# A change to a kernel

A Trainium2 kernel in raw Bass. Each change is traced through the code before it is run; then its result is given, and at the end why.

## The inputs

From the reference program:

~~~python
D_MODEL = 1024
BATCH = 1
SEQ = 128
DEPTH = 1
DEC_BATCH = 1
DEC_SEQ = 512
PAST_LEN = 256
GRID_W = 64
D_ATTN = D_MODEL // 2
HEAD_DIM = 64
N_HEADS_A = D_ATTN // HEAD_DIM
WIN_ROWS = 8
WIN_COLS = 16
D_POOL = D_MODEL // 4
POOL_WINDOWS = (2, 4, 8, 16)
POOL_GROUP_DIM = D_POOL // len(POOL_WINDOWS)
D_CONV = D_MODEL // 4
CONV_WIDTH = 31
D_MIX = D_ATTN + D_POOL + D_CONV
D_IN = 3 * D_ATTN + D_POOL + 2 * D_CONV
N_EXPERTS = 16
N_GROUPS = 4
EXPERTS_PER_GROUP = N_EXPERTS // N_GROUPS
TOP_K = 2
D_FF = 512
EPS = 1e-6
kernel_name = "hybrid_natten_pool_conformer_moe_diffusion_step"
_drawn_inputs = setup_inputs
def setup_inputs(seed: int = 0) -> dict:
    key = jax.random.key(seed)
    ks = jax.random.split(key, 32)
    def nrm(k, shape, s):
        return jax.random.normal(k, shape, jnp.float32) * s
    return {
        "x_prompt": nrm(ks[0], (BATCH, SEQ, D_MODEL), 1.0),
        "x_sample": nrm(ks[1], (DEC_BATCH, DEC_SEQ, D_MODEL), 1.0),
        "cache_k": nrm(ks[2], (DEC_BATCH, DEPTH, PAST_LEN, N_HEADS_A, HEAD_DIM), 1.0),
        "cache_v": nrm(ks[3], (DEC_BATCH, DEPTH, PAST_LEN, N_HEADS_A, HEAD_DIM), 1.0),
        "c": nrm(ks[4], (DEC_BATCH, D_MODEL), 1.0),
        "c_ctx": nrm(ks[5], (D_MODEL,), 1.0),
        "w_ada": nrm(ks[6], (DEPTH, D_MODEL, 6 * D_MODEL), 0.5 * D_MODEL ** -0.5),
        "b_ada": nrm(ks[7], (DEPTH, 6 * D_MODEL), 0.02),
        "norm1_g": 1.0 + nrm(ks[8], (DEPTH, D_MODEL), 0.1),
        "norm2_g": 1.0 + nrm(ks[9], (DEPTH, D_MODEL), 0.1),
        "w_in": nrm(ks[10], (DEPTH, D_MODEL, D_IN), D_MODEL ** -0.5),
        "w_out": nrm(ks[11], (DEPTH, D_MIX, D_MODEL), D_MIX ** -0.5),
        "rpb": nrm(ks[12], (DEPTH, N_HEADS_A, 2 * WIN_ROWS - 1, 2 * WIN_COLS - 1), 0.1),
        "pool_w": nrm(ks[13], (DEPTH, len(POOL_WINDOWS), POOL_GROUP_DIM, POOL_GROUP_DIM), POOL_GROUP_DIM ** -0.5),
        "pool_scale": 1.0 + nrm(ks[14], (DEPTH, D_POOL), 0.1),
        "conv_w": nrm(ks[15], (DEPTH, CONV_WIDTH, D_CONV), CONV_WIDTH ** -0.5),
        "conv_b": nrm(ks[16], (DEPTH, D_CONV), 0.02),
        "conv_ln_g": 1.0 + nrm(ks[17], (DEPTH, D_CONV), 0.1),
        "conv_ln_b": nrm(ks[18], (DEPTH, D_CONV), 0.02),
        "conv_pw_w": nrm(ks[19], (DEPTH, D_CONV, D_CONV), D_CONV ** -0.5),
        "conv_pw_b": nrm(ks[20], (DEPTH, D_CONV), 0.02),
        "w_router": nrm(ks[21], (D_MODEL, N_EXPERTS), D_MODEL ** -0.5),
        "b_router": nrm(ks[22], (N_EXPERTS,), 0.01),
        "moe_w_gate": nrm(ks[23], (DEPTH, N_EXPERTS, D_MODEL, D_FF), D_MODEL ** -0.5),
        "moe_w_up": nrm(ks[24], (DEPTH, N_EXPERTS, D_MODEL, D_FF), D_MODEL ** -0.5),
        "moe_w_down": nrm(ks[25], (DEPTH, N_EXPERTS, D_FF, D_MODEL), D_FF ** -0.5),
        "final_g": 1.0 + nrm(ks[26], (D_MODEL,), 0.1),
    }
def setup_inputs(seed=0):
    import zlib
    import numpy as np
    out = dict(_drawn_inputs(seed))
    spreads = {}
    factors = {'cache_k': 3.01,
     'rpb': 8.0,
     'pool_scale': 2.688,
     'conv_b': 6.061,
     'conv_ln_g': 2.879,
     'conv_ln_b': 6.258,
     'conv_pw_b': 8.0}
    for name, (base, spread) in spreads.items():
        noise = np.random.default_rng([zlib.crc32(name.encode()), seed]).standard_normal(out[name].shape)
        drawn = base * np.exp(spread * noise) if base else spread * noise
        out[name] = __import__('jax').numpy.asarray(drawn.astype(out[name].dtype))
    for name, factor in factors.items():
        out[name] = (out[name] * factor).astype(out[name].dtype)
    return out
~~~

## The kernel

This version passes the check below. Parts that the changes do not touch are left out, as marked.

~~~python
from contextlib import ExitStack
import numpy as np
import concourse.bass as bass
from concourse import mybir
from concourse.alu_op_type import AluOpType as ALU
ACT = mybir.ActivationFunctionType
F32 = mybir.dt.float32
U32 = mybir.dt.uint32
I32 = mybir.dt.int32
AX = mybir.AxisListType
P = 128
D = 1024
KD = D // P
NCTX = 128
NLAT = 512
NTOK = NLAT + NCTX
TT = NTOK // P
ROWS, COLS = 8, 64
G, GC = 8, 8
H, DH = 8, 64
DA = H * DH
PAST = 256
WR, WC = 8, 16
NE, NG, EPG = 16, 4, 4
DFF = 512
FC = DFF // P
TAPS = 31
HALO = TAPS // 2
EPS = 1e-6
NEG = -1e30
PADP = 8
LP = NLAT + 2 * PADP + NCTX + 2 * PADP
LC = NLAT + 2 * HALO + NCTX + 2 * HALO
# ... lines 34 to 40 stand in the diff
def held(c):
    return P if c > 96 else 96 if c > 64 else 64
def most_overflow():
    left, n = 2 * NTOK, 0
    for least in sorted(c + 1 + EXTRA * (p == WIDE) for p, c in enumerate(CAP)) + [P] * (2 * NTOK // P):
        if left < least:
            return n
        left, n = left - least, n + 1
MAXOV = most_overflow()
MAXOV += MAXOV % 2
NT = NE + MAXOV + 2
MORE = NE + MAXOV
BIG = MORE + 1
WTILE = VISIT.index(WIDE)
FIRST = 2
RING = 6
CW = [("ident", P), ("tri", P), ("ones", P), ("iota", P), ("tok", TT), ("tie", 16),
      ("edge", 32), ("invw", 2), ("mask", 3 * 256), ("thr", 8), ("fold", 16), ("caps", NE - 2)]
CO, _o = {}, 0
for _n, _w in CW:
    CO[_n] = (_o, _o + _w)
# ... lines 62 to 75 left out
def shape_constants():
# ... lines 77 to 80 left out
    put("ident", np.eye(P))
# ... lines 82 to 98 left out
    put("caps", np.array([c + EXTRA * (q == WIDE) for q, c in enumerate(CAP)][2:])[None, :])
# ... lines 100 to 103 left out
    for v, t in enumerate((0, 1, 3)):
# ... lines 105 to 155 left out
NTH = {key: n for n, (key, _) in enumerate(PLAN)}
# ... lines 157 to 164 left out
TURN = {key: sum(1 for k, w in TAKEN[:n + 1] if w == who) for n, (key, who) in enumerate(TAKEN)}
# ... lines 166 to 171 left out
LOADNO = {key: n for n, (key, _) in enumerate(LOADS)}
# ... lines 173 to 176 left out
def build(nc, t):
    ctx = ExitStack()
    def sb(name, shape, dt=F32):
        return ctx.enter_context(nc.sbuf_tensor(name, shape, dt))
    def sem(name):
        return ctx.enter_context(nc.semaphore(name))
    bank = [ctx.enter_context(nc.psum_tensor(f"bank{i}", [P, 512], F32)) for i in range(8)]
# ... lines 184 to 187 left out
    rc = sb("rc", [P, KD * NTOK])
# ... lines 189 to 211 left out
    ident = K("ident")
# ... lines 213 to 230 left out
    odd = rb[:, 0:12288].rearrange("p (q n) -> p q n", q=3)
    bc2 = rb[:, 12288:14336].rearrange("p (b n) -> p b n", b=2)
    h2 = rb[:, 14336:16384].rearrange("p (b n) -> p b n", b=2)
    rowhot = rb[:, 12288:12288 + 10 * P].rearrange("p (b n) -> p b n", b=10)
    tilehot = rb[:, 13568:13568 + 10 * NT].rearrange("p (b n) -> p b n", b=10)
    firsthot = rb[:, 14100:14110].rearrange("p (a e) -> p a e", e=2)
    before = rb[:, 13568 + 10 * NT:13568 + 10 * NT + (TT + 1) * NE]
    up, s1, s2 = (rc[:, i * 2 * LP:(i + 1) * 2 * LP].rearrange("p (m n) -> p m n", m=2) for i in range(3))
    mT = rc[:, :].rearrange("p (k n) -> p k n", k=KD)
    xn = re[:, 0:2048].rearrange("p (b n) -> p b n", b=2)
    junk = re[:, 2048:3072]
    junk2 = ra[:, 4096:5120]
    e0, e1, e2, e3 = 2 * LC, 2 * LC + 2 * NTOK, 2 * LC + 2 * NTOK + 2 * NACC, 2 * LC + 4 * NTOK + 2 * NACC
    yc = re[:, 0:e0].rearrange("p (m n) -> p m n", m=2)
    sg = re[:, e0:e1].rearrange("p (m n) -> p m n", m=2)
    acc = re[:, e1:e2].rearrange("p (m n) -> p m n", m=2)
    df = re[:, e2:e3].rearrange("p (m n) -> p m n", m=2)
    rs = re[:, 0:NTOK]
    mrow = re[0:48, 5312:5440]
    vrow, cwrow, rprow = re[:, 5000:5128], re[:, 5128:5256], re[:, 5256:5304]
# ... lines 251 to 256 stand in the diff
    wset = [[slots[:, s, :] for s in EVEN], [odd[:, q, :] for q in range(3)]]
    fy = slots[:, :, :].rearrange("p a b -> p (a b)")[:, 0:2 * TT * D].rearrange("p (c k n) -> p c k n", c=TT, k=2)
    xg2 = ra[0:EXTRA, 3072:4096]
    gs2, hidT2 = (ra[:, o:o + P].rearrange("p (f n) -> p f n", f=FC) for o in (4352, 4608))
    yo2 = ra[:, 4736:4992]
    diag = rb[:, 14336:14336 + 2 * TT * P].rearrange("p (k c n) -> p k c n", k=2, c=TT)
    picked = rb[:, 15616:15616 + NTOK]
    ylast = ra[:, 3072:4096]
    pa_, pb_ = ra[:, 4096:4416], ra[:, 4416:4736]
    rw = re[:, 5120:5440]
    S = {n: sem(n) for n in """cst_in rest_in w3_in vec_in cw_in small_in poolw_in cachek_in cachev_in rpb_in rpad_out rwin_out raw_in bc_in bc2_in
        psum_full evac_a evac_d cond_zero cond_ready ssq_ready ms_ready sqrt_ready xn_ready mod_ready h_ready h0_ready
# ... lines 269 to 275 stand in the diff
    w_slot = [sem(f"w_slot{i}") for i in range(3)]
    w_odd = [sem(f"w_odd{i}") for i in range(3)]
    x_in = [sem(f"x_in{i}") for i in range(TT)]
    h2_out = [sem(f"h2_out{i}") for i in range(2)]
    xg_in = [sem(f"xg_in{i}") for i in range(2)]
    y_out = [sem(f"y_out{i}") for i in range(2)]
    fy_in = [sem(f"fy_in{i}") for i in range(TT)]
    def chained(eng, name):
        n = [0]
        def link(ins):
            n[0] += 1
            ins.then_inc(S[name], 1)
            eng.wait_ge(S[name], n[0])
        return link
    def filled(eng, *key):
        eng.wait_ge(S["psum_full"], NTH[key] + 1)
        return bank[BANK[key]]
    def emptied(eng, *key):
        eng.wait_ge(S["evac_a" if WHO[key] == "A" else "evac_d"], TURN[key])
    def group(ap):
        return ap.rearrange("p (r g c) -> p g c r", r=ROWS, g=G)
# ... lines 297 to 302 left out
    def ge(eng, s, n):
        if not (isinstance(n, int) and n <= 0):
            eng.wait_ge(S[s] if isinstance(s, str) else s, n)
    def over_tiles(eng, body, over_body=None):
        for n in range(NE):
            body(n // 2, n % 2)
        eng.wait_ge(S["oi_ready"], 1)
        more = eng.value_load(oi[0:1, 0:1], min_val=0, max_val=MAXOV)
        for b in range(2):
            with eng.If(more > b):
                (over_body or body)(NE // 2, b)
        with eng.If(more > 2):
            with eng.Fori(NE // 2 + 1, NE // 2 + MAXOV // 2) as i:
                for b in range(2):
                    with eng.If(more > i * 2 + (b - NE)):
                        (over_body or body)(i, b)
                eng.nop()
    def turn(i, b):
        return 2 * i + b if isinstance(i, int) else NE
    def place(n):
        return VISIT[n] if n < NE else n
    def cap(n):
# ... lines 325 to 330 stand in the diff
        return 16 * sum(pieces(m) for m in range(b, min(n, NE), 2))
    def y_stored(i, b):
        if isinstance(i, int):
            return stored(b, 2 * i + b) + 16 * max(0, i - NE // 2)
        return i * 16 + (stored(b, NE) - 16 * (NE // 2))
    block = ctx.enter_context(nc.Block())
    @block.sync
    def _(sp):
        sp.dma_start(cst[:, 0:P], t["consts"][:, 0:P]).then_inc(S["cst_in"], 16)
        for n, (key, _) in enumerate(LOADS):
            for i in range(TT) if n == 0 else ():
                if i < 4:
                    sp.dma_start(x[:, i, :], t["x_sample"][0, i * P:(i + 1) * P]).then_inc(x_in[i], 16)
                else:
                    sp.dma_start(x[:, 4, :], t["x_prompt"][0]).then_inc(x_in[4], 16)
            if n == 3:
                sp.dma_start(cst[:, P:], t["consts"][:, P:]).then_inc(S["rest_in"], 16)
            if n == 6:
                sp.dma_start(pww[:, :, :], t["conv_pw_w"][0].rearrange("(k p) n -> p k n", p=P)).then_inc(S["small_in"], 16)
                sp.dma_start(wr, t["w_router"].rearrange("(k p) n -> p k n", p=P)).then_inc(S["small_in"], 16)
                sp.dma_start(br, t["b_router"].rearrange("(a n) -> a n", a=1).to_broadcast([P, NE])).then_inc(S["small_in"], 16)
# ... lines 352 to 364 left out
            if n == 13:
# ... lines 366 to 369 left out
                for c in (96, 64):
                    at_q = [q for q in range(NE) if held(CAP[q]) == c]
# ... lines 372 to 375 left out
            if key == ("in", 3):
                dst = slots[:, SLOT[n], :].rearrange("p (k n) -> p k n", k=KD)
                sp.dma_start(dst[:, 0:2], src[:, 0:2]).then_inc(S["w3_in"], 16)
                sp.dma_start(dst[:, 2:KD], src[:, 2:KD]).then_inc(w_slot[SLOT[n]], 16)
                continue
            sp.dma_start(slots[:, SLOT[n], 0:k * w].rearrange("p (k n) -> p k n", k=k), src).then_inc(w_slot[SLOT[n]], 16)
        def expert(q, e):
            if q < 2:
                return t["moe_w_gate" if q == 0 else "moe_w_up"][0, e].rearrange("(p k) n -> p (k n)", k=KD)
            return t["moe_w_down"][0, e].rearrange("(k p) n -> p k n", p=P)
        def load(b, q, e):
            s = w_odd[q] if b else w_slot[EVEN[q]]
            dst = wset[b][q] if q < 2 else wset[b][q].rearrange("p (k n) -> p k n", k=FC)
            sp.dma_start(dst, expert(q, e)).then_inc(s, 16)
        for q in range(3):
            sp.wait_ge(S["psum_full"], NTH[LOADS[NLOAD - 3 + q][1]] + 1)
            load(0, q, 0)
            if q == 0:
                emptied(sp, "aT", 4)
                load(1, 0, 1)
                for r in (1, 2):
                    src = t["w_ada"][0].rearrange("(k p) n -> p k n", p=P)[:, :, 512 * (9 + r):512 * (10 + r)]
# ... lines 398 to 403 stand in the diff
            sp.wait_ge(S["y_evac_d"], tile + 1)
            if not isinstance(tile, int) or held(cap(tile)) == P:
                row = place(tile) * P if isinstance(tile, int) else tile * P
                sp.dma_start(t["yd"][bass.ds(row, P), :], yo[:, b, :]).then_inc(y_out[b], 16)
                if isinstance(tile, int) and tile == WTILE:
                    sp.wait_ge(S["more_y_evac"], 1)
                    for q in range(4):
                        sp.dma_start(t["yd"][MORE * P:MORE * P + EXTRA, 256 * q:256 * q + 256],
                                     yo2[32 * q:32 * q + 32, :]).then_inc(S["more_out"], 16)
                return
            row = place(tile) * P
            for h in range(2):
                sp.dma_start(t["yd"][row:row + 64, 512 * h:512 * h + 512],
                             yo[64 * h:64 * h + 64, b, 0:512]).then_inc(y_out[b], 16)
            if held(cap(tile)) == 96:
                for q in range(4):
                    sp.dma_start(t["yd"][row + 64:row + 96, 256 * q:256 * q + 256],
                                 yo[32 * q:32 * q + 32, b, 512:768]).then_inc(y_out[b], 16)
        for tile in range(NE - 2):
            b = tile % 2
# ... lines 424 to 427 left out
            sp.wait_ge(S["gu_full"], tile * 4 + 2)
            load(b, 0, e)
            sp.wait_ge(S["gu_full"], tile * 4 + 4)
            load(b, 1, e)
            sp.wait_ge(S["y_full"], tile * 2 + 2)
# ... lines 433 to 435 left out
        def load_more(b, tile, n):
            at_n = slice(n + 1, n + 2) if isinstance(n, int) else bass.ds(n + 1, 1)
            e = sp.value_load(oi[0:1, at_n], min_val=0, max_val=NE - 1)
            sp.wait_ge(S["gu_full"], tile * 4 + 2)
            load(b, 0, e)
            sp.wait_ge(S["gu_full"], tile * 4 + 4)
            load(b, 1, e)
            sp.wait_ge(S["y_full"], tile * 2 + 2)
# ... lines 444 to 474 left out
    def _(act):
        link = chained(act, "act_chain")
        sc = nc.scalar
        def evac(out, in_, func=ACT.Copy, last=True, **kw):
            ins = sc.activation(out, in_, func, **kw)
# ... lines 480 to 482 left out
        for name, rows in VR:
# ... lines 484 to 486 left out
            act.dma_start(vrow[o:o + rows, :], src.rearrange("(a p) -> a p", p=P)).then_inc(S["vec_in"], 16)
            o += rows
# ... lines 489 to 495 left out
        def square(i):
# ... lines 497 to 499 left out
            sc.activation(junk, x[:, i, :], ACT.Square, accum_out=ss[:, 0, i:i + 1]).then_inc(S["ssq_ready"], 1)
        def root(i):
            act.wait_ge(S["ms_ready"], i + 1)
            sc.activation(ss[:, 1, i:i + 1], ss[:, 0, i:i + 1], ACT.Sqrt).then_inc(S["sqrt_ready"], 1)
# ... lines 504 to 506 left out
        sc.activation(cond[:, :, 0], V("c_ctx"), ACT.Silu)
        sc.activation(cond[:, :, 1], V("c"), ACT.Silu).then_inc(S["cond_ready"], 1)
# ... lines 509 to 572 left out
        def swish():
            act.wait_ge(S["yn_ready"], 1)
            for m in range(2):
                for dst, src in ((sg[:, m, 0:NLAT], acc[:, m, 0:NLAT]),
                                 (sg[:, m, NLAT:NTOK], acc[:, m, CTXC:CTXC + NCTX])):
                    ins = sc.activation(dst, src, ACT.Silu, scale=V("conv_ln_g")[:, m:m + 1], bias=V("conv_ln_b")[:, m:m + 1])
            ins.then_inc(S["act_ready"], 1)
        emptied(act, "muc")
        sc.activation(sg[:, :, 0:NLAT], acc[:, :, 0:NLAT], ACT.Square)
        sc.activation(sg[:, :, NLAT:NTOK], acc[:, :, CTXC:CTXC + NCTX], ACT.Square).then_inc(S["sq_ready"], 1)
        for j in range(4):
            b = filled(act, "v", j)
            evac(vl[:, j, :, 0:DH], b[:, :].rearrange("p (h e) -> p h e", h=H))
            if j == 2:
                emptied(act, "varc")
                sc.activation(rs, rs, ACT.Sqrt).then_inc(S["sd_ready"], 1)
# ... lines 589 to 619 left out
        for j in range(STEPS):
            for s in (2 * j - 2, 2 * j - 1) if 1 <= j < PAIRS + 1 else ():
                ge(act, "pv_done", j - 1)
# ... lines 623 to 633 left out
        for j in range(2):
            emptied(act, "Sc", j)
            sc.activation(pr[:, j, :], pr[:, j, :], ACT.Exp).then_inc(S["expc_done"], 1)
# ... lines 637 to 640 left out
        def rms2(i):
# ... lines 642 to 644 left out
            sc.activation(junk2, x[:, i, :], ACT.Square, accum_out=ss[:, 0, i:i + 1]).then_inc(S["ssq2_ready"], 1)
            act.wait_ge(S["ms2_ready"], i + 1)
            sc.activation(ss[:, 1, i:i + 1], ss[:, 0, i:i + 1], ACT.Sqrt).then_inc(S["sqrt2_ready"], 1)
# ... lines 648 to 661 left out
                b = filled(act, "lg", 0)
                evac(rw[:, 0:(TT - 1) * NE].rearrange("p (q e) -> p q e", e=NE),
                     b[:, 0:P].rearrange("p (q e) -> p q e", q=4)[:, :, 0:NE], ACT.Sigmoid)
            if i == TT + 1:
                b = filled(act, "lgT", 1)
                evac(adr[:, :], b[:, 0:P])
                b = filled(act, "lg", 1)
                evac(rw[:, (TT - 1) * NE:TT * NE], b[:, 0:NE], ACT.Sigmoid)
        for j in (10, 11):
            ada(j)
            adT(j)
        def xt_out(i, b):
            c = cap(turn(i, b))
            act.wait_ge(S["xt_full"], i * 4 + (2 * b + 1))
            ge(act, "gu_full", i * 8 + (4 * b - 4))
            sc.activation(xt[:, b, 0:4, 0:c], bank[0][:, :].rearrange("p (k n) -> p k n", k=4)[:, :, 0:c],
                          ACT.Copy).then_inc(S["xt_evac_a"], 1)
        def tiles(i, b):
            c = cap(turn(i, b))
            wide = turn(i, b) == WTILE
            n = c + EXTRA * wide
# ... lines 683 to 688 stand in the diff
                              ACT.Silu).then_inc(S["silu_done"], 1)
            xt_out(i + b, 1 - b)
            if turn(i, b) == WTILE - 1:
                act.wait_ge(S["more_xt"], 1)
                sc.activation(xt[:, 1 - b, :, P:P + EXTRA], bank[0][:, 0:256].rearrange("p (k n) -> p k n", k=KD),
                              ACT.Copy).then_inc(S["more_xt_evac"], 1)
            if turn(i, b) == 0:
                b_ = filled(act, "gateT")
                evac(adr[0:16, :], b_[0:16, 0:P])
# ... lines 698 to 703 stand in the diff
            if turn(i, b) == NE - 1:
                sc.activation(ylast[:, 0:512], bank[4][:, :], ACT.Copy).then_inc(S["y_evac_a"], 1)
                act.wait_ge(S["y_full"], 2 * NE)
                sc.activation(ylast[:, 512:D], bank[5][:, :], ACT.Copy).then_inc(S["y_evac_d"], 1)
            else:
                sc.activation(yo[:, b, 0:w], bank[4][:, 0:w], ACT.Copy).then_inc(S["y_evac_a"], 1)
            if wide:
                act.wait_ge(S["more_y"], 1)
                sc.activation(yo2, bank[2][:, 0:256], ACT.Copy).then_inc(S["more_y_evac"], 1)
        xt_out(0, 0)
        act.wait_ge(S["xt_full"], 2)
        sc.activation(xt[:, 0, 4:8, 0:P], bank[1][:, :].rearrange("p (k n) -> p k n", k=4), ACT.Copy).then_inc(S["xt_evac_d"], 1)
        over_tiles(act, tiles)
        sc.activation(ss[:, 1, 0:1], ss[:, 1, 0:1], ACT.Sqrt)
        for d in range(TT):
            act.wait_ge(S["x2_ready"], d + 1)
            sc.activation(fy[:, d, 1, :], x[:, d, :], ACT.Square, accum_out=ss[:, 0, d:d + 1]).then_inc(S["ssq3_ready"], 1)
            act.wait_ge(S["ms3_ready"], d + 1)
            sc.activation(ss[:, 1, d:d + 1], ss[:, 0, d:d + 1], ACT.Sqrt).then_inc(S["sqrt3_ready"], 1)
    @block.vector
    def _(dve):
# ... lines 725 to 737 left out
        def mean_of(i):
            if i % 2:
                dve.wait_ge(x_in[i], 16)
                link(v.tensor_tensor_reduce(rc[:, 4 * LP:4 * LP + D], x[:, i, :], x[:, i, :], 1.0, 0.0, ALU.mult, ALU.add,
# ... lines 742 to 803 left out
        def norm(u):
            dve.wait_ge(S["pv_done"], PAIRS + 4 * (u + 1))
            ob = bank[6 + u][:, 0:260].rearrange("p (h e) -> p h e", h=4)
# ... lines 807 to 811 left out
            emptied(dve, "S", 8 * tile + 7)
# ... lines 813 to 820 left out
        def weigh(tile):
# ... lines 822 to 825 left out
            v.tensor_tensor(by_rows(mT[:, 0:4, 0:NLAT], tile),
                            bank[6 + tile % 2][:, :].rearrange("p (m c r) -> p m c r", m=4, r=ROWS),
# ... lines 828 to 836 left out
        def add_mixed(i, hf):
# ... lines 838 to 840 left out
            cols = slice(512 * hf, 512 * hf + 512)
            link(v.tensor_tensor(b[:, :], b[:, :], bc[:, 0 if i < 4 else 1, cols], ALU.mult))
            v.tensor_tensor(x[:, i, cols], x[:, i, cols], b[:, :], ALU.add).then_inc(S["evac_d"], 1)
# ... lines 844 to 940 left out
        rank, rows = ranks[:, 0:n], ranks[:, n:]
# ... lines 942 to 959 left out
        order = base[:, 2:NE]
        link(v.tensor_copy(base[:, 0:2], K("iota")[:, 0:2]))
        link(v.scalar_tensor_tensor(key, rows, float(NE), K("iota")[:, 0:NE], ALU.mult, ALU.subtract))
        link(v.tensor_tensor(pairs, key[:, 2:NE].unsqueeze(1).to_broadcast([P, 14, 14]),
                             key[:, 2:NE].unsqueeze(2).to_broadcast([P, 14, 14]), ALU.is_gt))
        link(v.tensor_reduce(order, pairs, AX.X, ALU.add))
        b = filled(dve, "first", 1)
        evac(ridx[:, 1:2], b[:, 1:2])
        link(v.tensor_tensor(pairs, order.unsqueeze(2).to_broadcast([P, 14, 14]),
# ... lines 969 to 972 left out
        link(v.tensor_scalar(order, order, 2.0, None, ALU.add))
        link(v.tensor_tensor(excess, rows, capy, ALU.subtract))
# ... lines 975 to 1041 left out
        v.tensor_tensor(diag, ident.unsqueeze(1).unsqueeze(1).to_broadcast([P, 2, TT, P]),
                        wts[:, :, :].unsqueeze(3).to_broadcast([P, 2, TT, P]), ALU.mult).then_inc(S["diag_ready"], 1)
        b = filled(dve, "table")
        evac(ridx[:, 2:NT], b[:, 2:NT])
        def xt_out(i, b):
            c = cap(turn(i, b))
            dve.wait_ge(S["xt_full"], i * 4 + (2 * b + 2))
            ge(dve, "gu_full", i * 8 + (4 * b - 4))
            v.tensor_copy(xt[:, b, 4:8, 0:c],
                          bank[1][:, :].rearrange("p (k n) -> p k n", k=4)[:, :, 0:c]).then_inc(S["xt_evac_d"], 1)
        def selection():
            mine = ov
            link(v.tensor_scalar(mine, til, float(VISIT[-1]), None, ALU.is_equal))
            link(v.tensor_tensor(mine, mine, wts[:, :, :], ALU.mult))
            hots = rowhot.rearrange("p (k i) n -> p k i n", k=2)
            link(v.tensor_tensor(hots, hots, mine.unsqueeze(3).to_broadcast([P, 2, TT, P]), ALU.mult))
            v.tensor_tensor(hots[:, 0], hots[:, 0], hots[:, 1], ALU.add).then_inc(S["sel_ready"], 1)
        def tiles(i, b):
            c = cap(turn(i, b))
            wide = turn(i, b) == WTILE
            n = c + EXTRA * wide
            ge(dve, "y_full", i * 4 + (2 * b - 2))
# ... lines 1064 to 1073 stand in the diff
            xt_out(i + b, 1 - b)
            if turn(i, b) == 0:
                selection()
            if turn(i, b) == NE - 1:
                return
            dve.wait_ge(S["y_full"], i * 4 + (2 * b + 2))
            ge(dve, y_out[b], y_stored(i, b))
            a, w = {P: (512, 512), 96: (512, 256), 64: (256, 256)}[held(c)]
            v.tensor_copy(yo[:, b, a:a + w], bank[5][:, 0:w]).then_inc(S["y_evac_d"], 1)
        over_tiles(dve, tiles)
        def mean_square(c):
            dve.wait_ge(S["ssq3_ready"], c + 1)
            v.tensor_scalar(ss[:, 0, c:c + 1], ss[:, 0, c:c + 1], 1.0 / D, EPS, ALU.mult, ALU.add).then_inc(S["ms3_ready"], 1)
        def inverse(c):
            dve.wait_ge(S["sqrt3_ready"], c + 1)
            v.reciprocal(ss[:, 2, c:c + 1], ss[:, 1, c:c + 1]).then_inc(S["rms3_ready"], 1)
        def finished(c):
            dve.wait_ge(S["rms3_ready"], c + 1)
            v.scalar_tensor_tensor(fy[:, c, 1, :], x[:, c, :], ss[:, 2, c:c + 1], bc[:, 2, :],
                                   ALU.mult, ALU.mult).then_inc(S["out_ready"], 1)
        dve.wait_ge(S["bcend_in"], 16 * 3)
# ... lines 1095 to 1100 left out
        for c in range(TT):
            if c >= 1:
                mean_square(c - 1)
            for hf in range(2):
                dve.wait_ge(S["sum_ready"], 2 * c + hf + 1)
                cols = slice(512 * hf, 512 * hf + 512)
                link(v.tensor_tensor(fy[:, c, 0, cols], bank[(2, 6, 0)[c % 3] + hf][:, :], bc[:, 0 if c < 4 else 1, cols], ALU.mult))
# ... lines 1108 to 1116 left out
    def _(pool):
# ... lines 1118 to 1123 left out
        for name, rows in VR2:
# ... lines 1125 to 1128 left out
            pool.dma_start(cwrow[o:o + rows, :], src.rearrange("(a p) -> a p", p=P)).then_inc(S["cw_in"], 16)
        g.memset(poolw[:, :, :], 0.0).then_inc(S["rpad_ready"], 1)
        g.memset(vp[:, :, DH:DH + 1], 1.0).then_inc(S["ones_ready"], 1)
        g.memset(rc[:, 0:2 * LP], 0.0).then_inc(S["pads_ready"], 1)
# ... lines 1133 to 1141 left out
        def modulation(vec, a=0, n=KD):
            emptied(pool, "adT", 2 * vec + (a + n) // 4 - 1)
            m = mod[:, vec, :, a:a + n]
            def both(rows):
                return rows.unsqueeze(1).to_broadcast([P, 2, n])
# ... lines 1147 to 1176 left out
        def mean(src, m, half):
            p = slice(64 * half, 64 * half + 64)
# ... lines 1179 to 1219 left out
        for q, (vec, who) in enumerate(((0, 1), (0, 0), (2, 1), (1, 1))):
            pool.dma_start(bc[:, q, :], row(vec, who)).then_inc(S["bc_in"], 16)
        emptied(pool, "aT", 4)
        for q, vec in enumerate((2, 1)):
# ... lines 1224 to 1232 left out
        def gate_rows():
# ... lines 1234 to 1236 left out
            for q, src in enumerate((row(3, 1), row(3, 0), t["final_g"].rearrange("(a n) -> a n", a=1).to_broadcast([P, D]))):
                pool.dma_start(bc[:, q, :], src).then_inc(S["bcend_in"], 16)
        pool.wait_ge(h2_out[0], 16 * 3)
        pool.wait_ge(h2_out[1], 16 * 2)
        def gather(b, tile):
            c, at_n = P, bass.ds(tile, 1)
            if isinstance(tile, int):
                c, at_n = cap(tile), slice(place(tile), place(tile) + 1)
# ... lines 1245 to 1247 left out
            g.indirect_dma_start(xg[0:c, b, :], None, t["h2d"],
                                 bass.IndirectOffsetOnAxis(ap=gi[0:c, b:b + 1], axis=0)).then_inc(xg_in[b], 16)
        modulation(5)
        for b in range(2):
            emptied(pool, "first", b)
            g.indirect_dma_start(xg[:, b, :], None, t["h2d"],
                                 bass.IndirectOffsetOnAxis(ap=ridx[:, b:b + 1], axis=0)).then_inc(xg_in[b], 16)
        emptied(pool, "table")
        def tiles(i, b):
            pool.wait_ge(S["xt_full"], i * 4 + (2 * b + 2))
            gather(b, i * 2 + (2 + b))
            if turn(i, b) == 1:
                gate_rows()
            if turn(i, b) == WTILE - 2:
                g.indirect_dma_start(xg2, None, t["h2d"],
                                     bass.IndirectOffsetOnAxis(ap=ridx[0:EXTRA, MORE:MORE + 1], axis=0)).then_inc(S["more_in"], 16)
        def overflow(i, b):
            tiles(i, b)
            pool.wait_ge(xg_in[b], i * 16 + 32)
            pool.sem_inc(S["xg_seen"], 1)
        over_tiles(pool, tiles, overflow)
        for b in range(2):
            pool.wait_ge(xg_in[b], 16 * (NE // 2 + 1))
# ... lines 1271 to 1277 left out
    def _(pe):
        mm = nc.tensor.matmul
        def take(*key):
            if PRIOR[key] is not None:
                emptied(pe, *PRIOR[key])
            return bank[BANK[key]]
# ... lines 1284 to 1289 left out
        def transposes(key, tiles):
            b = take(*key)
            for q, ap in enumerate(tiles):
                ins = nc.tensor.transpose(b[:, q * P:(q + 1) * P], ap, ident)
# ... lines 1294 to 1297 left out
        give(nc.tensor.transpose(b[:, 0:NVEC], vrow[0:NVEC, :], ident[0:NVEC, 0:NVEC]))
        def ada(j):
# ... lines 1300 to 1305 left out
            for k in range(KD):
                for q in range(4):
                    ins = mm(b[32 * q:32 * q + 32, 0:P], cond[:, k, :], w[:, k, q * P:(q + 1) * P],
                             start=k == 0, stop=k == KD - 1)
            give(ins)
        def keep_warm(n):
            for _ in range(n):
                mm(bank[7][:, 0:P], ident, ident, start=True, stop=True)
        def adT(j):
            emptied(pe, "ada", j)
            b = take("adT", j)
            give(nc.tensor.transpose(b[:, 0:P], adr[:, :], ident))
# ... lines 1318 to 1328 left out
        give(nc.tensor.transpose(b[:, 0:NCW], cwrow[0:NCW, :], ident[0:NCW, 0:NCW]))
        def project(load, latent, prompt, width=512, begun=0):
            w = slot("in", load)[:, 0:KD * width].rearrange("p (k n) -> p k n", k=KD)
            n = width // P
            for m in range(n):
                b = bank[BANK[latent, m]] if begun else take(latent, m)
                for k in range(begun, KD):
                    if begun and m == 0:
                        pe.wait_ge(S["h_ready"], k + 1)
                    ins = mm(b[:, :], w[:, k, m * P:(m + 1) * P], hT[:, k, 0:NLAT], start=k == 0, stop=k == KD - 1)
                give(ins)
            b = take(prompt)
            for m in range(n):
                for k in range(KD):
                    ins = mm(b[:, m * P:(m + 1) * P], w[:, k, m * P:(m + 1) * P], hT[:, k, NLAT:NTOK],
# ... lines 1344 to 1350 left out
        def begin(k, ms):
            pe.wait_ge(S["h_ready"], k + 1)
            for m in ms:
                mm(bank[BANK["pa", m]][:, :], w3[:, k, m * P:(m + 1) * P], hT[:, k, 0:NLAT], start=k == 0, stop=False)
# ... lines 1355 to 1378 left out
        def channel_sums(key, pieces):
            b = take(key)
            for m, ap in enumerate(pieces):
                ins = mm(b[:, 0:ap.shape[1]], K("ones"), ap, start=m == 0, stop=m == 1)
# ... lines 1383 to 1389 left out
        for j in range(5):
            b = take("v", j) if j < 4 else take("vc")
            for k in range(KD):
                lhs = hT0[:, k, :] if j == 0 else hT[:, k, P * j - 64:P * j + 64] if j < 4 else hT[:, k, NLAT:NTOK]
                ins = mm(b[:, :], lhs, w[:, k, :], start=k == 0, stop=k == KD - 1)
# ... lines 1395 to 1405 left out
        for m in range(2):
            b = take("pl", m)
            give(mm(b[:, :], poolw[:, m, :], df[:, m, 0:NLAT], start=True, stop=True))
        b = take("plc")
        for m in range(2):
            ins = mm(b[:, m * P:(m + 1) * P], poolw[:, m, :], df[:, m, NLAT:NTOK], start=True, stop=True)
        give(ins)
        adT(8)
        def pw(m):
            pe.wait_ge(S["act_ready"], 1)
            b = take("pw", m)
            for k in range(2):
                ins = mm(b[:, :], pww[:, k, m * P:(m + 1) * P], sg[:, k, 0:NLAT], start=k == 0, stop=k == 1)
            give(ins)
        def pwc():
            b = take("pwc")
            for m in range(2):
                for k in range(2):
                    ins = mm(b[:, m * P:(m + 1) * P], pww[:, k, m * P:(m + 1) * P], sg[:, k, NLAT:NTOK],
                             start=k == 0, stop=k == 1)
            give(ins)
        def modT():
            pe.wait_ge(S["mod_ready"], 7)
            b = take("modT")
            give(nc.tensor.transpose(b[0:48, 0:P], mod[:, 2:5, :, :].rearrange("p v s k -> p (v s k)"), ident))
        def prompt_scores(j):
            b = take("Sc", j)
            for q in range(4):
                p = slice(64 * j, 64 * j + 64)
                ins = mm(b[:, q * P:(q + 1) * P], qT[p, q, NLAT:NTOK], kpT[p, q, :], start=True, stop=True)
            give(ins)
        wo = []
        def project_out(i, hf):
# ... lines 1439 to 1441 left out
            for k in (4, 5, 6, 7, 0, 1, 2, 3):
# ... lines 1443 to 1446 left out
                ins = mm(b[:, :], mT[:, k, i * P:(i + 1) * P], wo[k // 4][:, k % 4, 512 * hf:512 * hf + 512],
# ... lines 1448 to 1453 left out
        def score(pair):
            tile, m = pair // 4, pair % 4
            rows = [slice(64 * u, 64 * u + 64) for u in range(2)]
            b = [take("S", 2 * pair + u) for u in range(2)]
            for u, p in enumerate(rows):
                mm(b[u][:, 0:256], qT[p, m, tile * P:(tile + 1) * P], kT[p, m, tile * P:tile * P + 256],
                   start=True, stop=True)
            for u, p in enumerate(rows):
                give(mm(b[u][:, 256:512], qT[p, m, tile * P:(tile + 1) * P], kcT[p, m, :],
                        start=True, stop=True))
        def values(pair):
# ... lines 1465 to 1469 left out
            for q in range(4):
                for u in range(2):
                    h = 2 * m + u
                    v = (vl[:, tile, h, 0:DH], vl[:, (tile + 1) % 4, h, 0:DH], vc[:, 0, h, 0:DH], vc[:, 1, h, 0:DH])[q]
                    ins = mm(bank[6 + tile % 2][64 * u:64 * u + 64, m * P:(m + 1) * P], v, pts[:, u, q * P:(q + 1) * P],
# ... lines 1475 to 1478 left out
        for j in range(STEPS):
# ... lines 1480 to 1489 left out
            if j < PAIRS:
                for key in BESIDE.get(j, ()):
                    ge(pe, "mixed_ready", (j - 3) // 4)
                    beside[key[0]](*key[1:])
            if j >= 5 and j % 4 == 1:
                pe.wait_ge(S["spread_ready"], j // 4)
                ge(pe, "mixed_ready", j // 4 - 1)
# ... lines 1497 to 1501 left out
        for j in range(2):
# ... lines 1503 to 1507 left out
            ob = bank[6 + j]
            for q in range(4):
                mm(ob[:, 65 * q:65 * q + 65], pts[:, j, q * P:(q + 1) * P], vp[:, 2 * q + j, :],
# ... lines 1511 to 1513 left out
        def logits(last):
            b = take("lgT", last)
            for k in range(KD):
                for q in (k % 4,) if last else range(4):
                    tok = slice((TT - 1) * P, TT * P) if last else slice(q * P, (q + 1) * P)
                    ins = mm(b[32 * q:32 * q + 32, 0:P], wrb[:, k * NE:k * NE + 32], h2T[:, k, tok],
# ... lines 1520 to 1523 left out
            if last:
                give(mm(b[:, 0:NE], adr[:, :], K("fold"), start=True, stop=True))
            else:
                give(nc.tensor.transpose(b[:, 0:P], adr[:, :], ident))
# ... lines 1528 to 1552 left out
        mm(b[:, 0:n + NE], K("tri"), sel2, start=True, stop=False)
        for c in range(TT):
            w = TT - c
            ins = mm(b[:, (c + 1) * NE:n + NE].rearrange("p (a e) -> p a e", a=w), K("ones"),
# ... lines 1557 to 1560 left out
        for e in range(2):
            b = take("first", e)
            pe.wait_ge(S["rows_hot"], e + 1)
            for q in range(TT):
                ins = mm(b[:, 0:2], rowhot[:, e * TT + q, :], firsthot[:, q, :], start=q == 0, stop=q == TT - 1)
# ... lines 1566 to 1568 left out
        def table():
            b = take("table")
            pe.wait_ge(S["tiles_hot"], 2)
            for q in range(10):
                if q % TT == 0:
                    pe.wait_ge(S["rows_hot"], q // TT + 3)
                ins = mm(b[:, 0:NT], rowhot[:, q, :], tilehot[:, q, :], start=q == 0, stop=q == 9)
            give(ins)
        def xT(i, b, hf):
            if hf == 0:
                pe.wait_ge(xg_in[b], i * 16 + 16)
                ge(pe, "xt_evac_a", i * 2 + b)
                ge(pe, "xt_evac_d", i * 2 + b)
            c = cap(turn(i, b))
            for q in range(4):
                ins = nc.tensor.transpose(bank[hf][:, q * P:q * P + c], xg[0:c, b, 4 * hf + q:D:KD], ident[0:c, 0:c])
            ins.then_inc(S["xt_full"], 1)
        def weights(i, b, q):
            if b:
                pe.wait_ge(w_odd[q], i * 16 + (32 if q else 16))
            else:
# ... lines 1590 to 1596 stand in the diff
                    for k in range(KD):
                        for a in range(parts):
                            o = (2 * h + f) * P + a * m
# ... lines 1600 to 1618 stand in the diff
                for h in range(4):
                    ins = mm(to[32 * h:32 * h + 32, 0:256], ht[:, f], wd[:, f, 256 * h:256 * h + 256],
                             start=f == 0, stop=f == FC - 1)
            return ins
        def tiles(i, b):
            c = cap(turn(i, b))
            wide = turn(i, b) == WTILE
            rows = xt[:, b, :, :]
            n = c + EXTRA * wide
            w = weights(i, b, 0)
            pe.wait_ge(S["xt_evac_a"], i * 2 + (b + 1))
            pe.wait_ge(S["xt_evac_d"], i * 2 + (b + 1))
            if wide:
# ... lines 1632 to 1639 stand in the diff
                pe.wait_ge(S["mod_ready"], 8)
                give(nc.tensor.transpose(b_[0:16, 0:P], mod[:, 5, :, :].rearrange("p s k -> p (s k)"), ident))
            xT(i + b, 1 - b, 0)
            if turn(i, b) == 1:
                pe.wait_ge(S["sel_ready"], 1)
                pe.wait_ge(S["y_evac_a"], 1)
                pe.wait_ge(S["y_evac_d"], 1)
# ... lines 1647 to 1652 stand in the diff
                pe.wait_ge(S["more_in"], 16)
                for q in range(KD):
                    ins = nc.tensor.transpose(bank[0][:, EXTRA * q:EXTRA * q + EXTRA], xg2[:, q:D:KD],
                                              ident[0:EXTRA, 0:EXTRA])
                ins.then_inc(S["more_xt"], 1)
            wd = weights(i, b, 2)
            if turn(i, b) == 0:
                emptied(pe, "table")
                emptied(pe, "gateT")
            if turn(i, b) == 1:
                pe.wait_ge(S["sel_evac_a"], 1)
# ... lines 1664 to 1684 stand in the diff
        over_tiles(pe, tiles)
        pe.wait_ge(S["diag_ready"], 1)
        keep_warm(4)
        for c in range(TT):
            if c >= FIRST:
                pe.wait_ge(fy_in[c], 32)
            if c >= 2:
                pe.wait_ge(S["x2_ready"], max(1, c - 2))
            for hf in range(2):
                cols = slice(512 * hf, 512 * hf + 512)
                to = bank[(2, 6, 0)[c % 3] + hf]
                for q in range(2) if c >= FIRST else ():
                    mm(to[:, :], diag[:, q, c, :], fy[:, c, q, cols], start=q == 0, stop=False)
                if c == 0:
                    pe.wait_ge(S["y_evac_d" if hf else "y_evac_a"], NE)
                mm(to[:, :], picked[:, c * P:(c + 1) * P], ylast[:, cols], start=c < FIRST, stop=True).then_inc(S["sum_ready"], 1)
    ctx.close()
_INS = ["x_prompt", "x_sample", "cache_k", "cache_v", "c", "c_ctx", "w_ada", "b_ada", "norm1_g", "norm2_g", "w_in",
        "w_out", "rpb", "pool_w", "pool_scale", "conv_w", "conv_b", "conv_ln_g", "conv_ln_b", "conv_pw_w",
        "conv_pw_b", "w_router", "b_router", "moe_w_gate", "moe_w_up", "moe_w_down", "final_g"]
# ... lines 1705 to 1724 left out
~~~

## The check

Each version is built for the chip and then run in the instruction-level simulator with its race detector on. The run must end, and the outputs must be finite and agree with the reference within bounds. A version can fail by a data race, a semaphore race, a deadlock, NaN or inf, wrong values, a read of memory that it has not written, or a refusal by the build. The simulator fills memory that was never written with NaN and refuses most reads of bytes that still belong to an earlier tile.

## Change 1, to the kernel above

~~~diff
--- before.py
+++ after.py
@@ -34,7 +34,7 @@
 CTXP = NLAT + 2 * PADP
 CTXC = NLAT + 2 * HALO
 NACC = LC - 2 * HALO
-CAP = [P, P, P, 120, 108, 104, 96, 96, 80, 76, 72, 60, 56, 48, 44, 40]
+CAP = [P, P, P, 120, 108, 104, 96, 96, 80, 76, 72, 64, 64, 64, 64, 64]
 EXTRA = 32
 WIDE = 2
 VISIT = [0, 1, 12, 2, 6, 7, 13, 3, 8, 9, 14, 4, 10, 11, 15, 5]
@@ -251,6 +251,7 @@
     h2T = re[:, 0:5120].rearrange("p (k n) -> p k n", k=KD)
     xg = rc[:, 0:2048].rearrange("p (b n) -> p b n", b=2)
     xt = rc[:, 2048:4608].rearrange("p (b k n) -> p b k n", b=2, k=KD)
+    hid = rc[:, 4608:5120].rearrange("p (b n) -> p b n", b=2)
     yo = re[:, 0:2048].rearrange("p (b n) -> p b n", b=2)
     gs = re[:, 2048:3072].rearrange("p (b n) -> p b n", b=2)
     hidT = re[:, 3072:4096].rearrange("p (b f n) -> p b f n", b=2, f=FC)
@@ -269,7 +270,7 @@
         pads_ready rpad_ready ones_ready tap_done df_ready sq_ready sd_ready yn_ready
         act_ready bm_ready smax_done pv_done spread_ready mixed_ready o_free expc_done mrow_out kcache_out vcache_out
         ssq2_ready ms2_ready sqrt2_ready hn_ready h2_ready h2_last tiles_hot rows_hot route_ready ridx_ready oi_ready
-        xt_full xt_evac_a xt_evac_d gu_full silu_done hid_done y_full y_evac_a y_evac_d bcend_in
+        xt_full xt_evac_a xt_evac_d gu_full silu_done hid_done hidT_full hidT_evac_a hidT_evac_d y_full y_evac_a y_evac_d bcend_in
         sel_ready sel_full sel_evac_a sel_evac_d diag_ready sum_ready x2_ready ssq3_ready ms3_ready sqrt3_ready rms3_ready out_ready out_done
         more_in more_xt more_xt_evac more_y more_y_evac more_out
         zeros_ready zeros_out moe_stored over_stored gi_seen xg_seen gi_ready dve_chain pool_chain act_chain""".split()}
@@ -325,6 +326,10 @@
         return CAP[VISIT[n]] if n < NE else P
     def pieces(n):
         return 0 if n == NE - 1 else {P: 1, 96: 6, 64: 2}[held(cap(n))]
+    def small(n):
+        return n < NE and cap(n) == 64
+    def smalls(n):
+        return sum(small(m) for m in range(n + 1))
     def halves(ap, n):
         return ap[:, 0:2 * n].rearrange("p (f n) -> p f n", f=2)
     def stored(b, n):
@@ -398,6 +403,9 @@
                     sp.dma_start(odd[:, r, :].rearrange("p (k n) -> p k n", k=KD), src).then_inc(w_odd[r], 16)
         for r in (1, 2):
             sp.wait_ge(S["psum_full"], NTH["ada", 9 + r] + 1)
+            if r == 2:
+                for b in range(2):
+                    sp.wait_ge(xg_in[b], 16)
             load(1, r, 1)
         def store(b, tile):
             sp.wait_ge(S["y_evac_a"], tile + 1)
@@ -683,6 +691,9 @@
             ge(act, "hid_done", i * 4 + (2 * b - 2))
             for h in range(2):
                 act.wait_ge(S["gu_full"], i * 8 + (4 * b + h + 1))
+                if small(turn(i, b)):
+                    sc.activation(gs[:, b, P * h:P * h + P], bank[2][:, P * h:P * h + P], ACT.Silu).then_inc(S["silu_done"], 1)
+                    continue
                 if wide:
                     sc.activation(gs2[:, 2 * h:2 * h + 2], halves(bank[2 + h], n)[:, :, P:n], ACT.Silu)
                 sc.activation(halves(gs[:, b, 2 * c * h:], c), halves(bank[2 + h], n)[:, :, 0:c],
@@ -698,6 +709,11 @@
             if turn(i, b) == 1:
                 act.wait_ge(S["sel_full"], 1)
                 sc.activation(picked[:, 0:512], bank[4][:, :], ACT.Copy).then_inc(S["sel_evac_a"], 1)
+            if small(turn(i, b)):
+                act.wait_ge(S["hidT_full"], smalls(turn(i, b)))
+                ge(act, "y_full", i * 4 + (2 * b - 2))
+                sc.activation(hidT[:, b, 0:FC:2, 0:64], bank[6][:, 0:P].rearrange("p (f n) -> p f n", f=2),
+                              ACT.Copy).then_inc(S["hidT_evac_a"], 1)
             act.wait_ge(S["y_full"], i * 4 + (2 * b + 1))
             ge(act, y_out[b], y_stored(i, b))
             w = 256 if held(c) == 64 else 512
@@ -1064,10 +1080,18 @@
             for h in range(2):
                 dve.wait_ge(S["silu_done"], i * 4 + (2 * b + h + 1))
                 dve.wait_ge(S["gu_full"], i * 8 + (4 * b + h + 3))
+                if small(turn(i, b)):
+                    cols = slice(P * h, P * h + P)
+                    v.tensor_tensor(hid[:, b, cols], gs[:, b, cols], bank[3][:, cols], ALU.mult).then_inc(S["hid_done"], 1)
+                    continue
                 if wide:
                     v.tensor_tensor(hidT2[:, 2 * h:2 * h + 2], gs2[:, 2 * h:2 * h + 2], halves(bank[6 + h], n)[:, :, P:n], ALU.mult)
                 v.tensor_tensor(hidT[:, b, 2 * h:2 * h + 2, 0:c], halves(gs[:, b, 2 * c * h:], c),
                                 halves(bank[6 + h], n)[:, :, 0:c], ALU.mult).then_inc(S["hid_done"], 1)
+            if small(turn(i, b)):
+                dve.wait_ge(S["hidT_full"], smalls(turn(i, b)))
+                v.tensor_copy(hidT[:, b, 1:FC:2, 0:64],
+                              bank[7][:, 0:P].rearrange("p (f n) -> p f n", f=2)).then_inc(S["hidT_evac_d"], 1)
             if turn(i, b) == 1:
                 dve.wait_ge(S["sel_full"], 1)
                 v.tensor_copy(picked[:, 512:NTOK], bank[5][:, 0:P]).then_inc(S["sel_evac_d"], 1)
@@ -1590,7 +1614,7 @@
                 pe.wait_ge(w_slot[EVEN[q]], i * 16 + 16 * (EVEN_BASE[q] + 1))
             return wset[b][q].rearrange("p (k n) -> p k n", k=KD if q < 2 else FC)
         def gate_up(q, w, rows, n):
-            parts = 1 if n >= P else 2 if n > 64 else 4
+            parts = 1 if n >= P else 2
             m = P // parts
             for h in range(2):
                 for f in range(2):
@@ -1600,19 +1624,26 @@
                             ins = mm(bank[q + h][a * m:a * m + m, f * n:f * n + n], w[:, k, o:o + m], rows[:, k, 0:n],
                                      start=k == 0, stop=k == KD - 1)
                 ins.then_inc(S["gu_full"], 1)
+        def gate_up_small(to, w, rows):
+            for k in range(KD):
+                for h in range(2):
+                    ins = mm(to[64 * h:64 * h + 64, 0:256], rows[:, k, 0:64], w[:, k, 256 * h:256 * h + 256],
+                             start=k == 0, stop=k == KD - 1)
+                    if k == KD - 1:
+                        ins.then_inc(S["gu_full"], 1)
         def down_rows(hf, wd, ht, later):
             for f in range(FC):
                 if later and f == 2:
                     later()
                 ins = mm(bank[4 + hf][:, :], ht[:, f, :], wd[:, f, 512 * hf:512 * hf + 512], start=f == 0, stop=f == FC - 1)
             return ins
-        def down_halves(to, wd, ht, a, w, later):
-            for f in range(FC):
-                if later and f == 2:
+        def down_halves(to, wd, ht, a, w, order, later):
+            for n, f in enumerate(order):
+                if later and n == 2:
                     later()
                 for h in range(2):
                     ins = mm(to[64 * h:64 * h + 64, 0:w], ht[:, f, 0:64], wd[:, f, 512 * h + a:512 * h + a + w],
-                             start=f == 0, stop=f == FC - 1)
+                             start=n == 0, stop=n == FC - 1)
             return ins
         def down_quarters(to, wd, ht):
             for f in range(FC):
@@ -1632,8 +1663,12 @@
                 pe.wait_ge(S["more_xt_evac"], 1)
             if turn(i, b) == WTILE + 1:
                 pe.wait_ge(S["more_y_evac"], 1)
-            gate_up(2, w, rows, n)
-            gate_up(6, weights(i, b, 1), rows, n)
+            if small(turn(i, b)):
+                gate_up_small(bank[2], w, rows)
+                gate_up_small(bank[3], weights(i, b, 1), rows)
+            else:
+                gate_up(2, w, rows, n)
+                gate_up(6, weights(i, b, 1), rows, n)
             if turn(i, b) == 0:
                 table()
                 b_ = take("gateT")
@@ -1647,6 +1682,11 @@
                 for q in range(4):
                     nc.tensor.transpose(bank[4][:, q * P:(q + 1) * P], rowhot[:, q, :], ident)
                 nc.tensor.transpose(bank[5][:, 0:P], rowhot[:, 4, :], ident).then_inc(S["sel_full"], 1)
+            if small(turn(i, b)):
+                for h in range(2):
+                    pe.wait_ge(S["hid_done"], i * 4 + (2 * b + h + 1))
+                    ins = nc.tensor.transpose(bank[6 + h][:, 0:P], hid[:, b, P * h:P * h + P], ident)
+                ins.then_inc(S["hidT_full"], 1)
             xT(i + b, 1 - b, 1)
             if turn(i, b) == WTILE - 1:
                 pe.wait_ge(S["xt_evac_a"], i * 2 + (b + 2))
@@ -1664,21 +1704,27 @@
                 pe.wait_ge(S["sel_evac_d"], 1)
             ht = hidT[:, b]
             def later():
-                pe.wait_ge(S["hid_done"], i * 4 + (2 * b + 2))
+                if small(turn(i, b)):
+                    pe.wait_ge(S["hidT_evac_d"], smalls(turn(i, b)))
+                else:
+                    pe.wait_ge(S["hid_done"], i * 4 + (2 * b + 2))
             ge(pe, "y_evac_a", i * 2 + b)
             ge(pe, "y_evac_d", i * 2 + b)
-            pe.wait_ge(S["hid_done"], i * 4 + (2 * b + 1))
+            if small(turn(i, b)):
+                pe.wait_ge(S["hidT_evac_a"], smalls(turn(i, b)))
+            else:
+                pe.wait_ge(S["hid_done"], i * 4 + (2 * b + 1))
             if held(c) == P:
                 down_rows(0, wd, ht, later).then_inc(S["y_full"], 1)
                 if wide:
                     down_quarters(bank[2], wd, hidT2).then_inc(S["more_y"], 1)
                 down_rows(1, wd, ht, None).then_inc(S["y_full"], 1)
             elif held(c) == 96:
-                down_halves(bank[4], wd, ht, 0, 512, later).then_inc(S["y_full"], 1)
+                down_halves(bank[4], wd, ht, 0, 512, (0, 1, 2, 3), later).then_inc(S["y_full"], 1)
                 down_quarters(bank[5], wd, ht[:, :, 64:96]).then_inc(S["y_full"], 1)
             else:
-                down_halves(bank[4], wd, ht, 0, 256, later).then_inc(S["y_full"], 1)
-                down_halves(bank[5], wd, ht, 256, 256, None).then_inc(S["y_full"], 1)
+                down_halves(bank[4], wd, ht, 0, 256, (0, 2, 1, 3), later).then_inc(S["y_full"], 1)
+                down_halves(bank[5], wd, ht, 256, 256, (0, 2, 1, 3), None).then_inc(S["y_full"], 1)
         for hf in range(2):
             xT(0, 0, hf)
         keep_warm(4)
~~~

### Trace

1. Hunks in order.
   - `CAP`: its last five entries become 64. This feeds `MAXOV`, `NT` and `caps`.
   - `hid = rc[:, 4608:5120]` is a new SBUF view.
   - Semaphores `hidT_full`, `hidT_evac_a` and `hidT_evac_d` are added.
   - Helpers `small` and `smalls` are added.
   - sync: before `load(1, 2, 1)` there are waits on both `xg_in` at 16.
   - scalar: a small branch reads bank 2 by column half into `gs`, and a later copy takes bank 6 to `hidT`.
   - vector: a small branch computes `hid` from `gs` and bank 3, and a later copy takes bank 7 to `hidT`.
   - `gate_up`: the four-part case goes.
   - `gate_up_small` is new, on banks 2 and 3. `down_halves` gains `order`.
   - tensor `tiles`: dispatch, transposes of `hid` into banks 6 and 7, and new waits ahead of the down product.

2. Constants. `most_overflow` starts at 1280. The sorted needs are 65 five times (325), 73, 77, 81, 97, 97, 105, 109, 121 (total 1085), then 129 (1214). The next need is 129 against 66 left, so n = 14, `MAXOV` = 14, `NT` = 32. `tilehot` is 13568 to 13888 and `before` runs to 13984, below `firsthot` at 14100. This space is sound.

3. Which turns are small? `smalls` there gives 1, 2, 3, 4, 5. For a dynamic `i`, `turn` returns NE and `n < NE` is false; turns 16 and 17 also give false. The counts match one `hidT_full` increment per small tile.

4. Does `hid` overlap a live buffer? `xg` covers 0 to 2048 and `xt` 2048 to 4608 (2*8*160 = 2560), so `hid` takes the remaining 512 of the 5120 columns. The older reader is `mT` in `project_out`. The first `hid` write waits on `gu_full`, which comes later on the tensor queue, and the Trainium skill's TensorE page states that matmuls complete in program order. On the printed lines this closes.

5. Does the arithmetic of the layout hold? `gate_up_small` puts token t of hidden column 256h'+j at partition 64h'+t, column j. The transpose of columns P*h to P*h+P gives partition j, column 64h'+t, in bank 6+h, which is chunk f = 2h'+h. Bank 6 therefore supplies f = 0, 2 (`0:FC:2`) and bank 7 supplies f = 1, 3 (`1:FC:2`). The order (0, 2, 1, 3) with `later()` at n == 2 waits for `hidT_evac_d` before chunk 1. Values are right if each read sees finished data.

6. Accumulation flags. The groups for h = 0 and h = 1 interleave in one bank, on partitions 0-63 and 64-127. The Trainium skill's PSUM page gives the zero region as bank times quadrants written, so neither start clears the other. `down_halves` starts at n == 0 in each half. Legal.

7. When does `gu_full` rise for a small tile, and what is read then? Take turn 2 (i = 1, b = 0), base 8. Tensor at k = 7: h = 0 writes `to[0:64, 0:256]` of bank 2 and increments to 9; h = 1 then writes `to[64:128, 0:256]` of bank 2 and increments to 10. Scalar at h = 0: `act.wait_ge(S["gu_full"], i * 8 + (4 * b + h + 1))` is a wait for 9. It then reads `bank[2][:, P * h:P * h + P]`, all 128 partitions, columns 0 to 128. Partitions 64-127 belong to the h = 1 product, whose last accumulation is announced only by 10. In the old code each h had its own bank (`q + h`), so value 9 covered a whole bank; the new split by h is by partition on the writer and by column on the reader.

8. Does some other wait cover the missing h = 1 matmul? Ahead of the loop stands `hid_done` at the previous tile of that slot, which says nothing about this tile's gate. `xt_out` follows the loop. Nothing between the wait for 9 and the `activation` names 10. So the tensor write of bank 2 partitions 64-127 and the scalar read of the same bytes have no order. The PSUM page also warns that a tensor write and a scalar read on one bank and quadrant at once is a collision returning wrong data.

9. Vector side, same turn: h = 0 waits `silu_done` 3 and `gu_full` 8+0+3 = 11. Up h = 0 in bank 3 brings 11 and up h = 1 brings 12. `bank[3][:, cols]` again reads every partition, so partitions 64-127 of bank 3 race with the last up matmul. Turns 6, 10, 13 and 14 repeat it (turn 14: scalar waits for 57, where 58 is needed). At h = 1 both waits are full and that half is ordered.

10. Banks 6 and 7. The transposes wait `hid_done` for each column half, and `hidT_full` rises once after the second, covering both banks. Their evacuations are awaited by tensor before the down product ends, hence before the next `gate_up(6, ...)`. `hidT` writes by scalar follow `y_full` of the previous tile of that slot, and the vector copy has its own leading `y_full` wait. This part closes.

11. Could the new sync waits hang? `xg_in[b]` reaches 16 from the first gathers, which need routing and `ridx`, not the held `load(1, 2, 1)`. The weight is needed only at turn 1's down. Each slot's second gather comes after `xt_full`, which itself needed 16. No cycle and no ambiguous increment.

12. Other small-tile waits: scalar waits `hidT_full` before its `y_full`; tensor gives `hidT_full` after two `hid_done`, which need only `silu_done` and `gu_full`. No cycle.

13. Weighing: the layout, counts and storage hold, and no deadlock appears. The one fault is that `gu_full` base+1 and base+3 are taken as permission to read partitions the second half-matmul still writes. The order is missing on every schedule, and a race detector should meet it at turn 2. Wrong values would only be a consequence. The forecast is a data race on PSUM bank 2, then bank 3.

Verdict before the run: it fails with a data race (chance of passing: 4 in 100).

### Result

The version failed with a data race.

~~~text
PsumBankConflict: PSUM bank conflict (core 0): Activation READ(bank2) and the earlier PE WRITE(bank2) both use PSUM bank 2, partitions 64-95, and nothing orders them: the earlier instruction is PE instruction #1523 and engine Activation is only synchronized with PE instructions through #1522.
Prior Instruction I-5077 :  PE Matmult out=[dt.float32@bank2_set+32768:[[512, 64], [1, 256]]] in=[dt.float32@slots_set+7936:[[12288, 128], [1, 256]], dt.float32@rc_set+3168:[[5120, 128], [1, 64]]] start_tensor_calc=False stop_tensor_calc=True tile_size=(128, 64) tile_position=(0, 64)  update:S[gu_full]++1
Current Instruction I-1247 : ACT Activation wait:S[gu_full]>=9 out=[dt.float32@re_set+2048:[[5440, 128], [1, 128]]] in=[dt.float32@bank2_set:[[512, 128], [1, 128]], 0, 1, 0] func=ActivationFunctionType.Silu  update:S[silu_done]++1
~~~

## Trying a fix

Steps 7 to 9 found it: I-1247 waits for `gu_full` 9, PE #1522, but reads bank 2 across all partitions, while I-5077, PE #1523, writes 64-127 and brings 10. Small tiles need base+2 on scalar and, for the same slip on bank 3, base+4 on vector.

~~~diff
--- before.py
+++ after.py
@@ -691,5 +691,5 @@
             ge(act, "hid_done", i * 4 + (2 * b - 2))
             for h in range(2):
-                act.wait_ge(S["gu_full"], i * 8 + (4 * b + h + 1))
+                act.wait_ge(S["gu_full"], i * 8 + (4 * b + (2 if small(turn(i, b)) else h + 1)))
                 if small(turn(i, b)):
                     sc.activation(gs[:, b, P * h:P * h + P], bank[2][:, P * h:P * h + P], ACT.Silu).then_inc(S["silu_done"], 1)
@@ -1080,5 +1080,5 @@
             for h in range(2):
                 dve.wait_ge(S["silu_done"], i * 4 + (2 * b + h + 1))
-                dve.wait_ge(S["gu_full"], i * 8 + (4 * b + h + 3))
+                dve.wait_ge(S["gu_full"], i * 8 + (4 * b + (4 if small(turn(i, b)) else h + 3)))
                 if small(turn(i, b)):
                     cols = slice(P * h, P * h + P)
~~~

At turn 2 scalar now waits for 10 and vector for 12, so both partition halves are finished before either column half is read. Tensor reaches those counts before it waits on this tile's `hid_done`, so no cycle arises, and turns that are not small keep their counts. The remaining risk is a hidden fault in storage shared by `hid` or in the left-out capacity code. A pass is likely. Chance of passing: 85 in 100.

The patched version passed the check.

The patched version passed the check but was not run on a chip. The run confirms the two waits together; the vector wait was not tested alone. The patch cures the fault: both partition halves are finished before either column half is read. It keeps the whole change and gives up only the unsafe early read. Its forecast named left-out capacity code as a possible risk; no fault showed there.

## Why change 1 failed

A wait on `gu_full` covers only the matmuls up to the one that carries the awaited increment. The rule comes from the code and the message. Before the change, `gate_up` filled `bank[q + h]` before its increment, so each count covered a whole bank.

A chip could be harmed too, if the two accesses overlap in time. The PSUM page says a TensorE write and a ScalarE read on one bank and quadrant at once raise an error and return wrong data, and an early read would also miss the last sum.

The trace in hindsight. The forecast was right. Step 7 decided it, by setting a wait of 9 against a read of all partitions; step 8 found no wait for 10, and step 9 found the vector twin.

Two details are false. Step 9 says vector "waits `silu_done` 3"; for turn 2, h = 0, `i * 4 + (2 * b + h + 1)` is 5. Step 12 says the two `hid_done` "need only `silu_done` and `gu_full`"; the vector queue also has `ge(dve, "y_full", i * 4 + (2 * b - 2))` ahead of them, which an earlier tile meets, so there is still no cycle.

The patched version keeps the rest of the change, which settles the doubts of steps 2, 4, 10, 11 and 12 for the checker. Steps 4 and 11 leaned partly on left-out lines.

To carry over. When a change alters what a producer has written at each increment, compare the partitions and columns that each consumer reads with what its awaited count covers.
